# A change to a kernel

A Trainium2 kernel in Tile. Each change is traced through the code before it is run; then its result is given, and at the end why.

## The inputs

From the reference program:

~~~python
D_MODEL = 1024
BATCH = 1
SEQ = 512
DEPTH = 1
DEC_BATCH = 8
DEC_SEQ = 8
PAST_LEN = 4096
PAGE_SIZE = 128
M_HEADS = 4
M_HEAD_DIM = 128
M_WIDTH = M_HEADS * M_HEAD_DIM
M_CONV = 4
M_CHUNK = 64
R_HEADS = 8
R_HEAD_DIM = 64
R_WIDTH = R_HEADS * R_HEAD_DIM
R_DECAY_LORA = 64
R_A_LORA = 64
R_GATE_LORA = 128
R_COLS = 3 * R_WIDTH + R_DECAY_LORA + R_A_LORA + R_GATE_LORA
D_FF = 2816
F_CONV = 3
PLE_DIM = 256
EPS = 1e-6
GN_EPS = 64e-5
M_QK = 0
M_V = 2 * M_WIDTH
M_O = 3 * M_WIDTH
M_I = 4 * M_WIDTH
M_F = M_I + M_HEADS
M_END = M_F + M_HEADS
R_START = M_END
R_END = R_START + R_COLS
G_START = R_END
N_IN = G_START + 2 * D_MODEL
RC_R = 0
RC_K = R_WIDTH
RC_V = 2 * R_WIDTH
RC_W = 3 * R_WIDTH
RC_A = RC_W + R_DECAY_LORA
RC_G = RC_A + R_A_LORA
kernel_name = "mlstm_rwkv7_gated_hybrid_step"
_first_inputs = setup_inputs
_narrow_inputs = setup_inputs
~~~

The reference program's inputs, by name, type and shape:

~~~text
x_prompt: float32 [1, 512, 1024]
x_sample: float32 [8, 8, 1024]
state_mlstm_conv: float32 [1, 8, 3, 1024]
state_mlstm_C: float32 [1, 8, 4, 128, 128]
state_mlstm_n: float32 [1, 8, 4, 128]
state_mlstm_m: float32 [1, 8, 4]
state_rwkv_shift: float32 [1, 8, 1792]
state_rwkv_S: float32 [1, 8, 8, 64, 64]
state_ffn_conv: float32 [1, 8, 2, 2816]
p_prompt: float32 [1, 1, 512, 256]
p_sample: float32 [1, 8, 8, 256]
norm1_g: float32 [1, 1024]
w_in: float32 [1, 1024, 5896]
m_conv_w: float32 [1, 4, 1024]
m_conv_b: float32 [1, 1024]
m_i_bias: float32 [1, 4]
m_f_bias: float32 [1, 4]
m_norm_g: float32 [1, 512]
w_branch_m: float32 [1, 512, 1024]
r_mix: float32 [1, 1792]
r_w0: float32 [1, 512]
r_w2: float32 [1, 64, 512]
r_a0: float32 [1, 512]
r_a2: float32 [1, 64, 512]
r_g2: float32 [1, 128, 512]
r_kk: float32 [1, 512]
r_ka: float32 [1, 512]
r_rk: float32 [1, 8, 64]
r_ln_g: float32 [1, 512]
r_ln_b: float32 [1, 512]
w_branch_r: float32 [1, 512, 1024]
w_out: float32 [1, 1024, 1024]
norm2_g: float32 [1, 1024]
f_up: float32 [1, 1024, 5632]
f_conv_w: float32 [1, 3, 2816]
f_conv_b: float32 [1, 2816]
f_down: float32 [1, 2816, 1024]
ple_norm_g: float32 [1, 1024]
ple_gate_w: float32 [1, 1024, 1024]
ple_proj: float32 [1, 256, 1024]
final_norm_g: float32 [1024]
~~~

## The kernel

This version passes the check below. Parts that the changes do not touch are left out, as marked.

~~~python
import math
import numpy as np
import concourse.bass as bass
from concourse import mybir
F32 = mybir.dt.float32
F32R = mybir.dt.float32r
AF = mybir.ActivationFunctionType
ALU = mybir.AluOpType
AX = mybir.AxisListType
PSUM = bass.MemoryType.PSUM
DRAM = bass.MemoryType.DRAM
P = 128
D = 1024
TP = 512
NB = 8
TS = 8
T = TP + NB * TS
HF = T // 2
KD = D // P
NFF = 22
RT = 14
EPS = 1e-6
GN_EPS = 64e-5
KSC = 128.0 ** -0.5
DEC = math.exp(-0.5)
PLAN = ("r0 m0 g0 g1 g2 r1 m1 g3 g4 g5 r2 m2 g6 g7 g8 m3 r3 g9 g10 g11 g12 g13 g14 g15").split()
VEC = {}
# ... lines 28 to 35 left out
NV = _n
CST = {}
# ... lines 38 to 42 left out
NC_ = _n
def constants():
    c = np.zeros((P, NC_), np.float32)
    def put(name, a):
        c[:a.shape[0], CST[name]:CST[name] + a.shape[1]] = a
# ... lines 48 to 71 left out
def build(tc, nc, I, O):
    from contextlib import ExitStack
    V, S, G, TE, SY = nc.vector, nc.scalar, nc.gpsimd, nc.tensor, nc.sync
    st0 = ExitStack()
    def pool(stack, name, bufs=1, space=None, **kw):
        if space is not None:
            kw["space"] = space
        return stack.enter_context(tc.tile_pool(name=name, bufs=bufs, **kw))
    with st0:
        cp = pool(st0, "const")
        wp = pool(st0, "wts")
        ps = pool(st0, "ps", space=PSUM)
        dr = pool(st0, "dram", space=DRAM)
        def bank(tag="m", name="pm"):
            return ps.tile([P, 512], F32, tag=tag, name=name, bufs=4)
        vec = cp.tile([P, NV], F32, name="vec")
        cst = cp.tile([P, NC_], F32, name="cst")
        def vcol(name, k=0, rows=P):
            return vec[0:rows, VEC[name] + k:VEC[name] + k + 1]
        def cc(name, w=P, rows=P, off=0):
            a = CST[name] + off
            return cst[0:rows, a:a + w]
        ident = cc("ident")
        ones = cc("ones")
        def wload(src, nk, m=P):
            wr = wp.tile([P, 4, P], F32, tag="wr", name="wr", bufs=4)
            wh = wp.tile([P, 4, P], F32R, tag="wh", name="wh", bufs=3)
            wl = wp.tile([P, 4, P], F32R, tag="wl", name="wl", bufs=3)
            SY.dma_start(wr[:, 0:nk, 0:m], src)
            S.copy(wh[:, 0:nk, 0:m], wr[:, 0:nk, 0:m])
            V.tensor_tensor(wl[:, 0:nk, 0:m], wr[:, 0:nk, 0:m], wh[:, 0:nk, 0:m], ALU.subtract)
            return wh, wl
        def mm3(pss, wh, wl, j, m, xh, xl, start, stop):
            for hf in range(2):
                TE.matmul(pss[hf][0:m, 0:HF], wh[:, j, 0:m], xh[:, hf * HF:(hf + 1) * HF], start=start, stop=False)
            for hf in range(2):
                TE.matmul(pss[hf][0:m, 0:HF], wh[:, j, 0:m], xl[:, hf * HF:(hf + 1) * HF], start=False, stop=False)
            for hf in range(2):
                TE.matmul(pss[hf][0:m, 0:HF], wl[:, j, 0:m], xh[:, hf * HF:(hf + 1) * HF], start=False, stop=stop)
        def dense(src, xs, m=P):
            pss = [bank("d", "pd") for _ in range(2)]
            n = len(xs)
            for k0 in range(0, n, 4):
                nk = min(4, n - k0)
                wh, wl = wload(src[:, k0:k0 + nk, :], nk, m)
                for j in range(nk):
                    k = k0 + j
                    mm3(pss, wh, wl, j, m, xs[k][0], xs[k][1], k == 0, k == n - 1)
            return pss
        def split(pl, tag, src, bufs=1, scale=None):
            xh = pl.tile([P, T], F32R, tag=tag + "h", name=tag + "h", bufs=bufs)
            xl = pl.tile([P, T], F32R, tag=tag + "l", name=tag + "l", bufs=bufs)
            S.copy(xh, src)
            V.tensor_tensor(xl, src, xh, ALU.subtract)
            return xh, xl
        def token_blocks():
            return [(w, slice(w * P, (w + 1) * P), P) for w in range(4)] + [(4, slice(TP, T), 64)]
        nhalf = cp.tile([P, 1], F32, name="nhalf")
        G.memset(nhalf, -0.5)
        def inv_sqrt(t, n):
            G.tensor_tensor(t, t, nhalf[0:t.shape[0], :].to_broadcast([t.shape[0], n]), ALU.pow)
        def to_rows(pl, cols, g, tag):
            bc = pl.tile([P, 5, P], F32, tag=tag, name="bc")
            S.copy(bc.rearrange("p w (g x) -> p w g x", g=g), cols.unsqueeze(3).to_broadcast([P, 5, g, P // g]))
            a, b = bank(), bank()
            for w, c, n in token_blocks():
                o = a[:, c] if w < 4 else b[:, 0:64]
                TE.transpose(o, bc[0:n, w, :], ident[0:n, 0:n])
            return a, b
        def rms_scale(pl, sq_tiles):
            pm = bank()
            n = len(sq_tiles)
            cols = pl.tile([P, 5, 1], F32, tag="rsc", name="rsc")
            G.memset(cols, 1.0)
            for w, c, m in token_blocks():
                for i, sq in enumerate(sq_tiles):
                    TE.matmul(pm[0:m, w:w + 1], sq[:, c], ones[:, 0:1], start=i == 0, stop=i == n - 1)
            V.tensor_scalar(cols[:, 0:4, 0], pm[:, 0:4], 1.0 / D, EPS, ALU.mult, ALU.add)
            V.tensor_scalar(cols[0:64, 4, :], pm[0:64, 4:5], 1.0 / D, EPS, ALU.mult, ALU.add)
            inv_sqrt(cols[:, :, 0], 5)
            return to_rows(pl, cols, 1, "rsb")
        def scale_rows(out, x, g, rs):
            V.scalar_tensor_tensor(out[:, 0:TP], x[:, 0:TP], g, rs[0], ALU.mult, ALU.mult)
            V.scalar_tensor_tensor(out[:, TP:T], x[:, TP:T], g, rs[1][:, 0:64], ALU.mult, ALU.mult)
        def evac_pad(dst, pss, pre):
            S.copy(dst[:, pre:pre + HF], pss[0][:, 0:HF])
            S.copy(dst[:, pre + HF:pre + TP], pss[1][:, 0:TP - HF])
            d = dst[:, pre + TP:pre + TP + NB * (pre + TS)].rearrange("p (b x) -> p b x", b=NB)
            S.copy(d[:, :, pre:pre + TS], pss[1][:, TP - HF:HF].rearrange("p (b x) -> p b x", b=NB))
        def smp(t, pre):
            return t[:, pre + TP:pre + TP + NB * (pre + TS)].rearrange("p (b x) -> p b x", b=NB)
# ... lines 163 to 166 left out
        d_pp = [dr.tile([P, T], F32, name=f"d_pp{m}") for m in range(8)]
        d_th = [dr.tile([P, T], F32, name=f"d_th{m}") for m in range(16)]
        d_y = [dr.tile([P, T], F32, name=f"d_y{m}") for m in range(8)]
        def sum_squares(pl, xt):
            acc = pl.tile([P, T], F32, tag="acc", name="acc")
            for k in range(KD):
                if k == 0:
                    V.tensor_tensor(acc, xt[0], xt[0], ALU.mult)
                else:
                    sq = pl.tile([P, T], F32, tag="sq", name="sq", bufs=2)
                    S.activation(sq, xt[k], AF.Square)
                    V.tensor_tensor(acc, acc, sq, ALU.add)
            return acc
        with ExitStack() as stn:
# ... lines 181 to 183 left out
            for k in range(2):
                pt = npool.tile([P, T], F32, name=f"pe{k}")
                SY.dma_start(pt, I["pe"][k])
                pts.append(pt)
            xt = []
            for k in range(KD):
                t = npool.tile([P, T], F32, name=f"x{k}")
                SY.dma_start(t, I["x"][k])
                xt.append(t)
                if k == 0:
                    SY.dma_start(cst, I["cst"])
                    SY.dma_start(vec, I["vec"])
            for k in range(2):
                pes.append(split(npool, f"pes{k}", pts[k]))
            rs = rms_scale(npool, [sum_squares(npool, xt)])
            for k in range(KD):
                xn = npool.tile([P, T], F32, tag="xnf", name="xnf", bufs=2)
                scale_rows(xn, xt[k], vcol("norm1_g", k), rs)
                xs1.append(split(xpool, f"xa{k}", xn))
            for m in range(8):
                pss = dense(I["ple_proj"][m], pes)
                t = npool.tile([P, T], F32, tag="ppo", name="ppo", bufs=2)
# ... lines 206 to 210 left out
        rp = pool(stR, "rwkv")
        def zeroed(pl, shape, name, val=0.0, dt=F32):
            t = pl.tile(shape, dt, name=name)
            G.memset(t, val)
            return t
        stm = mp.tile([P, KD, 24], F32, name="stm")
        SY.dma_start(stm, I["st_mconv"])
        sts = rp.tile([P, RT, NB], F32, name="sts")
        SY.dma_start(sts, I["st_shift"])
        m0 = mp.tile([4, NB], F32, name="m0")
        SY.dma_start(m0, I["st_m"])
        o_mconv = mp.tile([P, KD, 27], F32, name="o_mconv")
        o_shift = rp.tile([P, RT, 9], F32, name="o_shift")
        dv = cp.tile([P, 64], F32, name="dv")
# ... lines 225 to 233 left out
        V.tensor_scalar(oka, vec[:, VEC["r_ka"]:VEC["r_ka"] + 4], -0.5, 1.0, ALU.mult, ALU.add)
        nkk_v = dv[:, 30:34]
        V.tensor_scalar(nkk_v, vec[:, VEC["r_kk"]:VEC["r_kk"] + 4], -1.0, None, ALU.mult)
        hng = dv[:, 34:38]
        V.tensor_scalar(hng, vec[:, VEC["m_norm_g"]:VEC["m_norm_g"] + 4], 0.5, None, ALU.mult)
        def r_tile(j, tag, bufs=1):
            pss = dense(I["w_in"][j], xs1)
            zr = rp.tile([P, 585], F32, tag="zr", name="zr", bufs=2)
# ... lines 242 to 247 left out
            tm = rp.tile([P, 584], F32, tag="zt", name="zt", bufs=1)
            S.activation(tm, zr[:, 1:585], AF.Copy, scale=omix[:, j:j + 1])
            xm = rp.tile([P, T], F32, tag=tag, name=tag, bufs=bufs)
# ... lines 251 to 260 left out
        rmask = rp.tile([P, T], F32, name="rmask")
# ... lines 262 to 264 left out
        NPP = 1
        QS = [zeroed(rp, [P, 2, 5, 64], f"QS_{i}") for i in range(NPP)]
        TS_ = [zeroed(rp, [P, 2, 4, 64], f"TS_{i}") for i in range(NPP)]
        WP = [zeroed(rp, [P, 592], f"WP_{i}", 1.0) for i in range(NPP)]
        YT = [zeroed(rp, [P, 5, P], f"YT_{i}") for i in range(NPP)]
        SD = [zeroed(rp, [P, P], f"SD_{i}") for i in range(2)]
        S0D = zeroed(rp, [P, NB, P], "S0D")
        def rwkv_pair(p):
            pb = p % NPP
            xr = r_tile(p, "xr")
            xk = r_tile(4 + p, "xk")
            xv = r_tile(8 + p, "xv")
            S0C = rp.tile([P, NB, 64], F32, tag="S0C", name="S0C")
            SY.dma_start(S0C, I["st_S"][p])
            for h in range(2):
                SY.dma_start(S0D[64 * h:64 * h + 64, :, 64 * h:64 * h + 64], I["st_S"][p, 64 * h:64 * h + 64])
            lw = rp.tile([P, P], F32, tag="lw", name="lw")
            SY.dma_start(lw, I["lora_wa"][:, p * P:(p + 1) * P])
            lg = rp.tile([P, P], F32, tag="lg", name="lg")
            SY.dma_start(lg, I["lora_g"][:, p * P:(p + 1) * P])
            def lora(w, rows, x, fn):
                for hf in range(2):
                    pm = bank()
                    TE.matmul(pm[:, 0:HF], w[rows, :], x[rows, hf * HF:(hf + 1) * HF], start=True, stop=True)
                    fn(pm[:, 0:HF], slice(hf * HF, (hf + 1) * HF))
            sp = rp.tile([P, T], F32, tag="t1", name="sp")
            lora(lw, slice(0, 64), xwa, lambda pm, c: S.activation(sp[:, c], pm, AF.Tanh, bias=hw0[:, p:p + 1], scale=0.5))
            V.tensor_scalar(sp, sp, 1.0, None, ALU.add)
            cs = rp.tile([P, T], F32, tag="t2", name="cs")
            V.tensor_tensor_scan(cs, rmask, sp, 0.0, ALU.mult, ALU.add)
            tha = rp.tile([P, T], F32, tag="t3", name="tha")
            lora(lw, slice(64, 128), xwa, lambda pm, c: S.activation(tha[:, c], pm, AF.Tanh, bias=ha0[:, p:p + 1], scale=0.5))
            W = WP[pb]
            Wp = W[:, 0:520].rearrange("p (c x) -> p c x", c=8)
            Ws = W[:, 520:592].rearrange("p (c x) -> p c x", c=8)
            sc = -0.5 * DEC
            S.activation(Wp[:, :, 1:65], cs[:, 0:TP].rearrange("p (c x) -> p c x", c=8), AF.Exp, scale=sc)
            S.activation(Ws[:, :, 1:9], cs[:, TP:T].rearrange("p (c x) -> p c x", c=8), AF.Exp, scale=sc)
            winv = rp.tile([P, T], F32, tag="t4", name="winv")
            S.activation(winv, cs, AF.Exp, scale=-sc)
            sq = rp.tile([P, T], F32, tag="t2", name="sq")
            S.activation(sq, xk, AF.Square, scale=vcol("r_kk", p))
            nkk = rp.tile([P, T], F32, tag="t5", name="nkk")
            pm = bank()
            kc = rp.tile([P, 5, 2], F32, tag="kc", name="kc")
            G.memset(kc, 1.0)
            for w, c, m in token_blocks():
                TE.matmul(pm[0:m, 2 * w:2 * w + 2], sq[:, c], cc("bones")[:, 0:128:64], start=True, stop=True)
            V.tensor_scalar(kc[:, 0:4, :], pm[:, 0:8].rearrange("p (w g) -> p w g", g=2), 1e-24, None, ALU.max)
            V.tensor_scalar(kc[0:64, 4, :], pm[0:64, 8:10], 1e-24, None, ALU.max)
            inv_sqrt(kc.rearrange("p w g -> p (w g)"), 10)
            scale_rows(nkk, xk, nkk_v[:, p:p + 1], to_rows(rp, kc, 2, "t2"))
            AR = rp.tile([P, 9 * P], F32, tag="AR", name="AR")
            BK = rp.tile([P, 9 * P], F32, tag="BK", name="BK")
            def slots(t, inner):
                a = t[:, 0:1024].rearrange("p (i s x) -> p i s x", i=4, s=4)
                return (a[:, :, 1:3, :] if inner else a[:, :, 0:4:3, :]), t[:, 1024 + 64 * inner:1024 + 64 * inner + 64]
            def pr(t):
                return t[:, 0:TP].rearrange("p (i s x) -> p i s x", i=4, s=2)
            def Wv(o):
                return W[:, 0:520].rearrange("p (i s x) -> p i s x", i=4, s=2)[:, :, :, o:o + 64], Ws[:, :, o:o + 8]
            def put(t, inner, a, b, bs=None):
                d, ds = slots(t, inner)
                V.tensor_tensor(d, pr(a), b if bs is not None else pr(b), ALU.mult)
                if bs is None:
                    V.tensor_tensor(ds, a[:, TP:T], b[:, TP:T], ALU.mult)
                else:
                    V.tensor_tensor(ds.rearrange("p (b x) -> p b x", b=NB), a[:, TP:T].rearrange("p (b x) -> p b x", b=NB), bs, ALU.mult)
            w1, w1s = Wv(1)
            w0, w0s = Wv(0)
            put(AR, 0, xr, w1, w1s)
            put(AR, 1, nkk, w0, w0s)
            na = rp.tile([P, T], F32, tag="t2", name="na")
            V.tensor_scalar(na, tha, -0.5, -0.5, ALU.mult, ALU.add)
            V.tensor_tensor(na, na, winv, ALU.mult)
            put(BK, 1, nkk, na)
            k2 = rp.tile([P, T], F32, tag="t1", name="k2")
            S.activation(k2, tha, AF.Identity, scale=hka[:, p:p + 1], bias=oka[:, p:p + 1])
            V.tensor_tensor(k2, k2, xk, ALU.mult)
            put(BK, 0, k2, winv)
            bon = rp.tile([P, T], F32, tag="bon", name="bon")
            V.scalar_tensor_tensor(bon, xr, vcol("r_rk", p), k2, ALU.mult, ALU.mult)
            for hf in range(2):
                c = slice(hf * HF, (hf + 1) * HF)
                pm = bank()
                TE.matmul(pm[:, 0:HF], cc("bones"), bon[:, c], start=True, stop=True)
                V.tensor_tensor(bon[:, c], pm[:, 0:HF], xv[:, c], ALU.mult)
            G0 = rp.tile([P, 2, 5, P], F32, tag="G0", name="G0")
            G1 = rp.tile([P, 2, 4, P], F32, tag="G1", name="G1")
            def gmat(out, h, c):
                r = slice(64 * h, 64 * h + 64)
                TE.matmul(out, BK[r, c * P:(c + 1) * P], AR[r, c * P:(c + 1) * P], start=True, stop=True)
            for par in range(2):
                for h in range(2):
                    pm = bank()
                    for i in range(4):
                        gmat(pm[:, i * P:(i + 1) * P], h, 2 * i + par)
                    Gd = (G0, G1)[par]
                    mk = cc(f"mk{par}").unsqueeze(1).to_broadcast([P, 4, P])
                    V.tensor_tensor(Gd[:, h, 0:4, :], pm.rearrange("p (i x) -> p i x", i=4), mk, ALU.mult)
            for h in range(2):
                pm = bank()
                gmat(pm[:, 0:P], h, 8)
                V.tensor_tensor(G0[:, h, 4, :], pm[:, 0:P], cc("mk2"), ALU.mult)
            sn = dr.tile([72, 256], F32, tag="sn", name="sn", bufs=2)
            sq_ = dr.tile([72, 256], F32, tag="sq", name="sqd", bufs=2)
            stt_ = dr.tile([72, 256], F32, tag="st", name="std", bufs=2)
            def view(t, par, blk):
                n, g0 = (10, 0) if par == 0 else (8, 40)
                return t[g0:g0 + 4 * n].rearrange("(g b) (s t) -> b s g t", b=4, s=16)[blk]
# ... lines 375 to 380 left out
            Nt = rp.tile([72, 16, 16], F32, tag="Z", name="Nt")
            SY.dma_start(Nt, sn.rearrange("q (s t) -> q s t", s=16))
            Qd = rp.tile([72, 16, 16], F32, tag="Qd", name="Qd")
            G.memset(Qd, 0.0)
            G.memset(Qd.rearrange("q s t -> q (s t)")[:, 0:256:17], 1.0)
            prd = rp.tile([72, 256], F32, tag="Z2", name="prd")
# ... lines 387 to 390 left out
            Td = rp.tile([72, 16, 16], F32, tag="Td", name="Td")
# ... lines 392 to 394 left out
            Q, TT = QS[pb], TS_[pb]
            X1 = rp.tile([P, 8, 64], F32, tag="Z2", name="X1")
# ... lines 397 to 416 left out
                    o = base + 32 * u
                    Gd = (G0, G1)[par]
                    G.tensor_copy(X1[o:o + 16].rearrange("p (h i) x -> p h i x", h=2)[:, :, :, 32 * u + 16:32 * u + 32],
                                  Gd[o:o + 16, :, 0:4, o + 16:o + 32])
            def each(fn):
                for n in range(8):
                    for par in range(2):
                        fn(n, n // 4, n % 4, par, 64 * (1 - par))
            pz = bank().rearrange("p (n x) -> p n x", n=8)
            each(lambda n, h, i, par, b: TE.matmul(pz[b:b + 64, n, :], X1[b:b + 64, n, :], TT[b:b + 64, h, i, :], start=True, stop=True))
            Z = rp.tile([P, 8, 64], F32, tag="Z", name="Z")
            S.copy(Z, pz)
            pq = bank().rearrange("p (n x) -> p n x", n=8)
            each(lambda n, h, i, par, b: TE.matmul(pq[b:b + 64, n, :], Z[b:b + 64, n, :], Q[b:b + 64, h, i, :], start=True, stop=True))
            pt = bank().rearrange("p (n x) -> p n x", n=16)
            each(lambda n, h, i, par, b: TE.matmul(pt[b:b + 32, n, :], Q[b:b + 32, h, i, 0:32], Z[b:b + 32, n, 0:32], start=True, stop=True))
            V.tensor_tensor(Q[:, :, 0:4, :], Q[:, :, 0:4, :], pq.rearrange("p (h i) x -> p h i x", h=2), ALU.add)
            for par in range(2):
                b = 64 * (1 - par)
                V.tensor_tensor(TT[b:b + 32, :, :, 0:32], TT[b:b + 32, :, :, 0:32],
                                pt[b:b + 32, 0:8, :].rearrange("p (h i) x -> p h i x", h=2), ALU.add)
            pz = bank().rearrange("p (n x) -> p n x", n=16)
            each(lambda n, h, i, par, b: TE.matmul(pz[b + 32:b + 64, n, :], (G0, G1)[par][b:b + 32, h, i, b + 32:b + 64],
                                                   TT[b:b + 32, h, i, 0:32], start=True, stop=True))
            Z2 = rp.tile([P, 8, 32], F32, tag="Z2", name="Z2")
            for par in range(2):
                b = 64 * (1 - par)
                S.copy(Z2[b + 32:b + 64], pz[b + 32:b + 64, 0:8, :])
            pq = bank().rearrange("p (n x) -> p n x", n=16)
            each(lambda n, h, i, par, b: TE.matmul(pq[b:b + 32, n, :], Z2[b + 32:b + 64, n, :], Q[b + 32:b + 64, h, i, 32:64], start=True, stop=True))
            for par in range(2):
                b = 64 * (1 - par)
                S.copy(Q[b:b + 32, :, 0:4, 32:64], pq[b:b + 32, 0:8, :].rearrange("p (h i) x -> p h i x", h=2))
            BT = rp.tile([P, 9, P], F32, tag="BT", name="BT")
            for c0 in (0, 4, 8):
                pm = bank()
                n = min(4, 9 - c0)
                for c in range(c0, c0 + n):
                    TE.transpose(pm[:, (c - c0) * P:(c - c0 + 1) * P], BK[:, c * P:(c + 1) * P], ident)
                S.copy(BT[:, c0:c0 + n, :], pm[:, 0:n * P].rearrange("p (c x) -> p c x", c=n))
            UV = rp.tile([P, 9, P], F32, tag="UV", name="UV")
            pm = bank()
            for w in range(4):
                TE.transpose(pm[:, w * P:(w + 1) * P], xv[:, w * P:(w + 1) * P], ident)
            pmv = pm.rearrange("p (w x) -> p w x", w=4)
            S.copy(UV[0:64, 0:8:2, :], pmv[0:64])
            S.copy(UV[64:128, 1:8:2, :], pmv[64:128])
            pm = bank()
            TE.transpose(pm[0:64, 0:P], xv[:, TP:T], ident)
            S.copy(UV[0:64, 8, :], pm[0:64, 0:P])
            Y = YT[pb]
            for c in range(9):
                par = c % 2
                i = c // 2
                Gd = (G0, G1)[par]
                hi = 64 * (1 - par)
                lo = 64 * par
                px = bank()[:, 0:P]
                if c == 8:
                    ARM = rp.tile([P, 1088], F32, tag="BK", name="ARM")
                    G.memset(ARM, 0.0)
                    av = ARM.rearrange("p (b x) -> p b x", b=NB)[:, :, 0:P].rearrange("p b (s x) -> p s b x", s=2)[:, :, :, 0:8]
                    V.tensor_copy(av, AR[:, 1024:1152].rearrange("p (s b x) -> p s b x", s=2, b=NB))
                    for b in range(NB):
                        TE.matmul(px, ARM[:, b * P:(b + 1) * P], S0D[:, b, :], start=b == 0, stop=b == NB - 1)
                elif c > 0:
                    TE.matmul(px, AR[:, c * P:(c + 1) * P], SD[c % 2], start=True, stop=True)
                Xs = rp.tile([P, P], F32, tag="Xs", name="Xs", bufs=2)
                for h in range(2):
                    f = slice(64 * h, 64 * h + 64)
                    TE.matmul(px[hi:hi + 64, f], Gd[lo:lo + 64, h, i, hi:hi + 64], UV[lo:lo + 64, c, f], start=c == 0, stop=True, skip_group_check=c > 0)
                xr_ = slice(hi, hi + 64) if c == 0 else slice(0, P)
                V.tensor_copy(Xs[xr_, :], px[xr_, :])
                pu = bank()[:, 0:P]
                for h in range(2):
                    f = slice(64 * h, 64 * h + 64)
                    TE.matmul(pu[hi:hi + 64, f], Q[hi:hi + 64, h, i, :], Xs[hi:hi + 64, f], start=True, stop=True)
                S.copy(UV[hi:hi + 64, c, :], pu[hi:hi + 64, :])
                py = bank()[:, 0:P]
                for h in range(2):
                    f = slice(64 * h, 64 * h + 64)
                    TE.matmul(py[lo:lo + 64, f], Gd[:, h, i, lo:lo + 64], UV[:, c, f], start=True, stop=True)
                if c == 0:
                    V.tensor_copy(Y[lo:lo + 64, i, :], py[lo:lo + 64, :])
                else:
                    V.tensor_tensor(Y[lo:lo + 64, i, :], py[lo:lo + 64, :], Xs[lo:lo + 64, :], ALU.add)
                if c < 8:
                    pS = bank()[:, 0:P]
                    TE.matmul(pS, BT[:, c, :], UV[:, c, :], start=True, stop=True)
                    if c == 7:
                        Sn = rp.tile([P, 64], F32, tag="So", name="So")
                    else:
                        Sn = SD[(c + 1) % 2]
                    wl = W[:, c * 65 + 64:c * 65 + 65]
                    if c > 0:
                        SW = rp.tile([P, P], F32, tag="SW", name="SW", bufs=2)
                        S.activation(SW, SD[c % 2], AF.Copy, scale=wl)
                    for h in range(2):
                        f = slice(64 * h, 64 * h + 64)
                        o = Sn[f, f] if c < 7 else Sn[f, :]
                        if c == 0:
                            V.tensor_scalar(o, pS[f, f], wl[f], None, ALU.mult)
                        else:
                            V.scalar_tensor_tensor(o, pS[f, f], wl[f], SW[f, f], ALU.mult, ALU.add)
                    if c == 7:
                        SY.dma_start(O["o_S_p"][p], Sn)
                else:
                    pS = bank()
                    for h in range(2):
                        f = slice(64 * h, 64 * h + 64)
                        UVM = rp.tile([P, NB, 64], F32, tag=f"t{4 + h}", name="UVM")
                        V.tensor_tensor(UVM, UV[:, 8, f].unsqueeze(1).to_broadcast([P, NB, 64]),
                                        cc("bmask", 8).unsqueeze(2).to_broadcast([P, NB, 64]), ALU.mult)
                        TE.matmul(pS[f, :], BT[:, 8, f], UVM, start=True, stop=True)
                    pv = pS.rearrange("p (b x) -> p b x", b=NB)
                    V.tensor_tensor(S0C, S0C, pv, ALU.add)
                    V.tensor_tensor(S0C, S0C, Ws[:, :, 8:9].to_broadcast([P, NB, 64]), ALU.mult)
                    SY.dma_start(O["o_S_s"][p], S0C)
            Yg = Y.rearrange("p w (h x) -> p (w h) x", h=2)
            s1 = rp.tile([P, 10], F32, tag="s1", name="s1")
# ... lines 537 to 539 left out
            yq = rp.tile([P, 10, 64], F32, tag="t3", name="yq")
            S.activation(yq, Yg, AF.Square)
            s2 = rp.tile([P, 10], F32, tag="s2", name="s2")
            V.tensor_reduce(s2, yq, AX.X, ALU.add)
            V.tensor_scalar(s2, s2, 1.0 / 64, GN_EPS, ALU.mult, ALU.add)
            inv_sqrt(s2, 10)
            V.tensor_tensor(Yg, Yg, s2.unsqueeze(2).to_broadcast([P, 10, 64]), ALU.mult)
            yc = rp.tile([P, T], F32, tag="yc", name="yc")
            pm = bank()
            for w in range(4):
                TE.transpose(pm[:, w * P:(w + 1) * P], Y[:, w, :], ident)
            S.activation(yc[:, 0:TP], pm, AF.Identity, scale=vcol("r_ln_g", p), bias=vcol("r_ln_b", p))
            pm = bank()
            TE.transpose(pm[:, 0:64], Y[0:64, 4, :], ident[0:64, 0:64])
            S.activation(yc[:, TP:T], pm[:, 0:64], AF.Identity, scale=vcol("r_ln_g", p), bias=vcol("r_ln_b", p))
            V.tensor_tensor(yc, yc, bon, ALU.add)
            lora(lg, slice(0, P), xgd, lambda pm, c: V.tensor_tensor(yc[:, c], pm, yc[:, c], ALU.mult))
            SY.dma_start(d_y[4 + p], yc)
        rowm = mp.tile([4, T], F32, tag="kt", name="rowm")
        G.memset(rowm, 1.0)
        G.memset(rowm[:, 0:1], 0.0)
        G.memset(rowm[:, TP:T].rearrange("p (b x) -> p b x", b=NB)[:, :, 0], 0.0)
        rown = mp.tile([4, T], F32, tag="hn", name="rown")
# ... lines 563 to 565 left out
        RQ = zeroed(mp, [P, T], "RQ")
        Mrow = mp.tile([4, T], F32, name="Mrow")
        colt = mp.tile([P, 5, 4, 4], F32, name="colt")
        s0b = mp.tile([P, 32], F32, name="s0b")
        V1 = [zeroed(mp, [P, 5, 129], f"V1_{i}", 1.0) for i in range(1)]
        def mlstm_rows():
            pss = dense(I["w_if"], xs1, 64)
            def row(name):
                return mp.tile([4, T], F32, tag=name, name=name)
            def srow(t):
                return t[:, TP:T].rearrange("p (b x) -> p b x", b=NB)
            li, xf, bc, t1, t2 = row("q"), row("k"), row("og"), row("zy"), row("zth")
            for hf in range(2):
                c = slice(hf * HF, (hf + 1) * HF)
# ... lines 580 to 583 left out
            S.activation(t1, t1, AF.Ln, bias=1.0)
            V.scalar_tensor_tensor(t2, xf, 0.0, t1, ALU.min, ALU.subtract)
            V.tensor_tensor_scan(bc, rowm, t2, 0.0, ALU.mult, ALU.add)
            a = RQ[0:4, :]
            V.tensor_tensor(a, li, bc, ALU.subtract)
# ... lines 589 to 591 left out
            V.tensor_tensor_scan(Mrow, rown, t1, 0.0, ALU.add, ALU.max)
            V.tensor_tensor(t2, bc, Mrow, ALU.add)
            S.activation(RQ[64:68, :], t2, AF.Exp, scale=-1.0)
            mo = mp.tile([4, 9], F32, name="mo")
            V.tensor_copy(mo[:, 0:1], t2[:, TP - 1:TP])
            V.tensor_copy(mo[:, 1:9], srow(t2)[:, :, TS - 1])
            SY.dma_start(O["o_m"], mo)
            m0b = m0.unsqueeze(2).to_broadcast([4, NB, TS])
# ... lines 600 to 606 left out
            s0 = mp.tile([4, NB], F32, name="s0")
            V.tensor_tensor(s0, m0, mT.rearrange("p b x -> p (b x)"), ALU.subtract)
            S.activation(s0, s0, AF.Exp)
            s0x = mp.tile([4, 4, NB], F32, name="s0x")
# ... lines 611 to 625 left out
        def qk_tile(j, tag):
            pss = dense(I["w_in"][RT + j], xs1)
            z = mp.tile([P, 603], F32, tag="zq", name="zq", bufs=2)
# ... lines 629 to 634 left out
            y = mp.tile([P, 600], F32, tag="zy", name="zy", bufs=1)
            def w(i):
                return vcol("m_conv_w", 8 * i + j)
# ... lines 638 to 640 left out
            th = mp.tile([P, 600], F32, tag="zth", name="zth", bufs=1)
            S.activation(th, y, AF.Tanh, scale=0.5)
            o = mp.tile([P, T], F32, tag=tag, name=tag, bufs=1)
            V.scalar_tensor_tensor(o[:, 0:TP], th[:, 0:TP], 1.0, y[:, 0:TP], ALU.add, ALU.mult)
            def sv(t):
                return t[:, TP:600].rearrange("p (b x) -> p b x", b=NB)[:, :, 3:11]
            def sv2(t):
                return t[:, TP:600].rearrange("p (b x) -> p b x", b=NB)
# ... lines 649 to 651 left out
        def mlstm_head(h):
# ... lines 653 to 655 left out
            v = mp.tile([P, T], F32, tag="zy", name="v", bufs=1)
            for hf in range(2):
                S.copy(v[:, hf * HF:(hf + 1) * HF], pss[hf][:, 0:HF])
            Vt = V1[0]
            pm = bank()
            for w in range(4):
                TE.transpose(pm[:, w * P:(w + 1) * P], v[:, w * P:(w + 1) * P], ident)
            S.copy(Vt[:, 0:4, 0:P], pm.rearrange("p (w x) -> p w x", w=4))
            pm = bank()
            TE.transpose(pm[0:64, 0:P], v[:, TP:T], ident)
            S.copy(Vt[0:64, 4, 0:P], pm[0:64, 0:P])
            C0 = mp.tile([P, NB, 129], F32, tag="C0", name="C0")
            SY.dma_start(C0, I["st_C"][h])
            pss = dense(I["w_in"][RT + 12 + h], xs1)
            og = mp.tile([P, T], F32, tag="og", name="og", bufs=1)
# ... lines 671 to 673 left out
            TE.matmul(pM, cc("sel", P, 4, P * h), Mrow[:, 0:TP], start=True, stop=True)
            Pj = []
            Eall = mp.tile([P, 1280], F32, tag="E", name="E")
            for j in range(4):
                n = TP - j * P
                pS = bank()
                TE.matmul(pS[:, 0:n], k[:, j * P:(j + 1) * P], q[:, j * P:TP], start=True, stop=True)
                E = Eall[:, P * (4 * j - j * (j - 1) // 2):P * (4 * j - j * (j - 1) // 2) + n]
                S.activation(E, pM[:, j * P:TP], AF.Exp, scale=-1.0, bias=colt[:, j, 0, h:h + 1])
                G.affine_select(E[:, 0:P], E[:, 0:P], [[1, P]], ALU.is_ge, 0.0, base=0, channel_multiplier=-1)
                V.scalar_tensor_tensor(E, pS[:, 0:n], 0.25 * KSC, E, ALU.mult, ALU.mult)
                Pj.append(E)
            pM = bank()
            TE.matmul(pM[0:64, 0:64], cc("sel", 64, 4, P * h), Mrow[:, TP:T], start=True, stop=True)
            pS = bank()
            TE.matmul(pS[0:64, 0:64], k[:, TP:T], q[:, TP:T], start=True, stop=True)
            Es = mp.tile([64, 64], F32, tag="Es", name="Es")
            V.tensor_tensor(Es, pM[0:64, 0:64], cc("msmp", 64, 64), ALU.add)
            S.activation(Es, Es, AF.Exp, scale=-1.0, bias=colt[0:64, 4, 0, h:h + 1])
            V.scalar_tensor_tensor(Es, pS[0:64, 0:64], 0.25 * KSC, Es, ALU.mult, ALU.mult)
            pn = [bank(), bank()]
            outs = []
            for i in range(4):
                o = pn[i // 2][:, (i % 2) * 129:(i % 2) * 129 + 129]
                for j in range(i + 1):
                    TE.matmul(o, Pj[j][:, (i - j) * P:(i - j + 1) * P], Vt[:, j, :], start=j == 0, stop=j == i)
                outs.append(o)
            pi = bank()
            QM = mp.tile([P, NB * 72], F32, tag="hn", name="QM")
            G.memset(QM, 0.0)
            G.tensor_copy(QM.rearrange("p (b x) -> p b x", b=NB)[:, :, 0:8], q[:, TP:T].rearrange("p (b x) -> p b x", b=NB))
            for b in range(NB):
                TE.matmul(pi[0:64, 0:129], QM[:, b * 64:b * 64 + 64], C0[:, b, :], start=b == 0, stop=b == NB - 1)
            hs = mp.tile([64, 129], F32, tag="hs", name="hs")
            S.activation(hs, pi[0:64, 0:129], AF.Copy, scale=colt[0:64, 4, 1, h:h + 1])
            pI = bank()
            TE.matmul(pI[0:64, 0:129], Es, Vt[0:64, 4, :], start=True, stop=True)
            V.tensor_tensor(hs, hs, pI[0:64, 0:129], ALU.add)
            outs.append(hs)
            hn = mp.tile([P, 5, P], F32, tag="hn", name="hn")
            st6 = mp.tile([P, 5, 6], F32, tag="st6", name="st6")
            mv = mp.tile([P, 5, 2], F32, tag="mv", name="mv")
            r = mp.tile([P, 5], F32, tag="hr", name="hr")
            sc = mp.tile([P, 5], F32, tag="hsc", name="hsc")
            for i in range(5):
                n = P if i < 4 else 64
                V.bn_stats(st6[0:n, i, :], outs[i][:, 0:P])
                V.bn_aggr(mv[0:n, i, :], st6[0:n, i, :])
                S.activation(r[0:n, i:i + 1], outs[i][:, 128:129], AF.Abs)
            for rows, i0, i1 in ((slice(0, P), 0, 4), (slice(0, 64), 4, 5)):
                rr, ss = r[rows, i0:i1], sc[rows, i0:i1]
# ... lines 725 to 732 left out
            for i in range(5):
                n = P if i < 4 else 64
                S.activation(hn[0:n, i, :], outs[i][:, 0:P], AF.Identity, scale=sc[0:n, i:i + 1], bias=r[0:n, i:i + 1])
            pm = bank()
            for w in range(4):
# ... lines 738 to 744 left out
            kt = mp.tile([P, 5, P], F32, tag="kt", name="kt")
# ... lines 746 to 754 left out
            for j in range(4):
                TE.matmul(pc[:, 0:129], kt[:, j, :], Vt[:, j, :], start=j == 0, stop=j == 3)
            co = mp.tile([P, 129], F32, tag="co", name="co")
            S.copy(co, pc[:, 0:129])
            SY.dma_start(O["o_C_p"][h], co)
            VM = mp.tile([64, NB, 129], F32, tag="E", name="VM")
            V.tensor_tensor(VM, Vt[0:64, 4, :].unsqueeze(1).to_broadcast([64, NB, 129]),
                            cc("bmask", 8, 64).unsqueeze(2).to_broadcast([64, NB, 129]), ALU.mult)
            V.tensor_tensor(C0, C0, s0b[:, 8 * h:8 * h + 8].unsqueeze(2).to_broadcast([P, NB, 129]), ALU.mult)
# ... lines 764 to 769 left out
        def gate(i):
            pss = dense(I["w_in"][RT + 16 + 8 * (i % 2) + i // 2], xs1)
            th = mp.tile([P, T], F32, tag="gst", name="gst", bufs=2)
            for hf in range(2):
                S.activation(th[:, hf * HF:(hf + 1) * HF], pss[hf][:, 0:HF], AF.Tanh, scale=0.5)
            SY.dma_start(d_th[i], th)
# ... lines 776 to 783 left out
        with ExitStack() as stG:
            gp = pool(stG, "gates", reuse_waits="tile")
            ys = []
            for k in range(8):
                y = gp.tile([P, T], F32, tag="yin", name="yin", bufs=2)
                SY.dma_start(y, d_y[k])
                ys.append(split(gp, f"y{k}", y))
            hmx, yrx = ys[0:4], ys[4:8]
            for m in range(8):
                acc = []
                for ab, xs in ((0, hmx), (1, yrx)):
                    pss = dense(I["w_br"][m, :, 4 * ab:4 * ab + 4, :], xs)
                    th = gp.tile([P, T], F32, tag="th", name="th", bufs=4)
                    SY.dma_start(th, d_th[2 * m + ab])
                    for hf in range(2):
                        c = slice(hf * HF, (hf + 1) * HF)
                        V.scalar_tensor_tensor(th[:, c], th[:, c], 1.0, pss[hf][:, 0:HF], ALU.add, ALU.mult)
                    acc.append(th)
                V.tensor_tensor(acc[0], acc[0], acc[1], ALU.add)
                xh = mg_pool.tile([P, T], F32R, name=f"mgh{m}")
                xl = mg_pool.tile([P, T], F32R, name=f"mgl{m}")
                S.activation(xh, acc[0], AF.Copy, scale=0.5)
                V.scalar_tensor_tensor(xl, acc[0], 0.5, xh, ALU.mult, ALU.subtract)
                mgs.append((xh, xl))
        stA.close()
        stF = ExitStack()
        rpool = pool(stF, "res", reuse_waits="tile")
        x1 = []
        def norm_split(xt, gname, tag):
            rs = rms_scale(fp, [sum_squares(fp, xt)])
            r = []
            for k in range(KD):
                xn = fp.tile([P, T], F32, tag="sq", name="xnf", bufs=2)
                scale_rows(xn, xt[k], vcol(gname, k), rs)
                r.append(split(xn_pool, f"xb{k}", xn))
            return r
        for m in range(8):
            x = rpool.tile([P, T], F32, name=f"res{m}")
            SY.dma_start(x, I["x"][m])
            pss = dense(I["w_out"][m], mgs)
            for hf in range(2):
                c = slice(hf * HF, (hf + 1) * HF)
                V.tensor_tensor(x[:, c], x[:, c], pss[hf][:, 0:HF], ALU.add)
            x1.append(x)
        stx.close()
        xn_pool = pool(stF, "xn2", reuse_waits="tile")
        fp = pool(stF, "ffn", reuse_waits="tile")
        xs2 = norm_split(x1, "norm2_g", "xb")
        stf = fp.tile([P, NFF, 16], F32, name="stf")
        SY.dma_start(stf, I["st_fconv"])
        o_f = fp.tile([P, NFF, 18], F32, name="o_f")
        def up(j):
            pss = dense(I["f_up"][j], xs2)
            u = fp.tile([P, 594], F32, tag="u", name="u", bufs=2)
# ... lines 838 to 843 left out
            y = fp.tile([P, 592], F32, tag="y", name="y", bufs=2)
            def w(i):
                return vcol("f_conv_w", NFF * i + j)
# ... lines 847 to 851 left out
            ac = fp.tile([P, T], F32, tag="ac", name="ac", bufs=2)
# ... lines 853 to 867 left out
        for m in range(8):
            pss = dense(I["ple_gate"][m], xs3)
            th = fp.tile([P, T], F32, tag="ac", name="gth", bufs=2)
            for hf in range(2):
                S.activation(th[:, hf * HF:(hf + 1) * HF], pss[hf][:, 0:HF], AF.Tanh, scale=0.5)
            pp = fp.tile([P, T], F32, tag="pp", name="pp", bufs=3)
# ... lines 874 to 877 left out
        for k in range(KD):
            scale_rows(x1[k], x1[k], vcol("final_norm_g", k), rs)
            SY.dma_start(O["o_y"][k], x1[k])
        stF.close()
OUTS = {
# ... lines 883 to 885 left out
def pack(i):
    f = np.float32
    a = {k: np.asarray(v) for k, v in i.items()}
    def cm(p, s, n):
        t = np.concatenate([p.reshape(TP, n), s.reshape(NB * TS, n)], 0).T
        return np.ascontiguousarray(t.reshape(n // P, P, T))
    def wpk(w):
        k, m = w.shape
        return np.ascontiguousarray(w.reshape(k // P, P, m // P, P).transpose(2, 1, 0, 3))
# ... lines 895 to 924 left out
    C = a["state_mlstm_C"][0].transpose(1, 2, 0, 3)
    n = a["state_mlstm_n"][0].transpose(1, 2, 0)[..., None]
    o["st_C"] = np.ascontiguousarray(np.concatenate([C, n], -1))
    S = a["state_rwkv_S"][0].reshape(NB, 4, 2, 64, 64)
# ... lines 929 to 934 left out
    def conv(t, n, w):
        t = t.transpose(1, 0, 2).reshape(n, 1 + NB, w).transpose(1, 2, 0)
        return np.ascontiguousarray(t[0:1][None]), np.ascontiguousarray(t[1:][None])
# ... lines 938 to 951 left out
def kernel(**inputs):
    import concourse.bacc as _bacc
    import concourse.tile as _tile
    from concourse.bass_utils import run_bass_kernel_spmd as _run
    arrays = pack(inputs)
    nc = _bacc.Bacc("TRN2", target_bir_lowering=False, num_devices=1)
    I = {k: nc.dram_tensor("i_" + k, v.shape, F32, kind="ExternalInput").ap() for k, v in arrays.items()}
    O = {k: nc.dram_tensor(k, s, F32, kind="ExternalOutput").ap() for k, s in OUTS.items()}
    with _tile.TileContext(nc) as tc:
        build(tc, nc, I, O)
    r = _run(nc, [{"i_" + k: v for k, v in arrays.items()}], core_ids=[0])
    return unpack({k: r.results[0][k] for k in OUTS})
~~~

## The check

Each version is built for the chip and then run in the instruction-level simulator with its race detector on. The run must end, and the outputs must be finite and agree with the reference within bounds. A version can fail by a data race, a semaphore race, a deadlock, NaN or inf, wrong values, a read of memory that it has not written, or a refusal by the build. The simulator fills memory that was never written with NaN and refuses most reads of bytes that still belong to an earlier tile. Tile gives a tile its slot at its first write; tiles of one tag take their slots in the order in which the code first writes them, while other ready work may be reordered; a deadlock over slots is found when the kernel is built. The race detector takes semaphore waits and drains, with what follows from them, as order. Queue order serves between TensorE's matmuls and transposes, except in the row-tile case below; on another engine it does not order a compute instruction's write after an earlier compute instruction's read, whatever the distance. It also counts as data races, when nothing orders them, two engines on one PSUM bank and 32-partition quadrant, reads included; two matmuls from different row tiles of one tiling mode into one bank and quadrant; and two Pool instructions in which different Q7 cores both read or both write the same 16 partitions, the cores being counted from each operand's start partition. A wait on an engine's compute instruction covers its earlier compute instructions. Most reads of SBUF or PSUM bytes last written under another tensor's name are refused, padding included.

## Change 1, to the kernel above

~~~diff
--- before.py
+++ after.py
@@ -82,8 +82,9 @@
         wp = pool(st0, "wts")
         ps = pool(st0, "ps", space=PSUM)
         dr = pool(st0, "dram", space=DRAM)
+        nbufs = {"d": 4, "r": 2, "m": 2}
         def bank(tag="m", name="pm"):
-            return ps.tile([P, 512], F32, tag=tag, name=name, bufs=4)
+            return ps.tile([P, 512], F32, tag=tag, name=name, bufs=nbufs[tag])
         vec = cp.tile([P, NV], F32, name="vec")
         cst = cp.tile([P, NC_], F32, name="cst")
         def vcol(name, k=0, rows=P):
@@ -130,10 +131,10 @@
         G.memset(nhalf, -0.5)
         def inv_sqrt(t, n):
             G.tensor_tensor(t, t, nhalf[0:t.shape[0], :].to_broadcast([t.shape[0], n]), ALU.pow)
-        def to_rows(pl, cols, g, tag):
+        def to_rows(pl, cols, g, tag, pt="m"):
             bc = pl.tile([P, 5, P], F32, tag=tag, name="bc")
             S.copy(bc.rearrange("p w (g x) -> p w g x", g=g), cols.unsqueeze(3).to_broadcast([P, 5, g, P // g]))
-            a, b = bank(), bank()
+            a, b = bank(pt), bank(pt)
             for w, c, n in token_blocks():
                 o = a[:, c] if w < 4 else b[:, 0:64]
                 TE.transpose(o, bc[0:n, w, :], ident[0:n, 0:n])
@@ -284,7 +285,7 @@
             SY.dma_start(lg, I["lora_g"][:, p * P:(p + 1) * P])
             def lora(w, rows, x, fn):
                 for hf in range(2):
-                    pm = bank()
+                    pm = bank("r")
                     TE.matmul(pm[:, 0:HF], w[rows, :], x[rows, hf * HF:(hf + 1) * HF], start=True, stop=True)
                     fn(pm[:, 0:HF], slice(hf * HF, (hf + 1) * HF))
             sp = rp.tile([P, T], F32, tag="t1", name="sp")
@@ -305,7 +306,7 @@
             sq = rp.tile([P, T], F32, tag="t2", name="sq")
             S.activation(sq, xk, AF.Square, scale=vcol("r_kk", p))
             nkk = rp.tile([P, T], F32, tag="t5", name="nkk")
-            pm = bank()
+            pm = bank("r")
             kc = rp.tile([P, 5, 2], F32, tag="kc", name="kc")
             G.memset(kc, 1.0)
             for w, c, m in token_blocks():
@@ -313,7 +314,7 @@
             V.tensor_scalar(kc[:, 0:4, :], pm[:, 0:8].rearrange("p (w g) -> p w g", g=2), 1e-24, None, ALU.max)
             V.tensor_scalar(kc[0:64, 4, :], pm[0:64, 8:10], 1e-24, None, ALU.max)
             inv_sqrt(kc.rearrange("p w g -> p (w g)"), 10)
-            scale_rows(nkk, xk, nkk_v[:, p:p + 1], to_rows(rp, kc, 2, "t2"))
+            scale_rows(nkk, xk, nkk_v[:, p:p + 1], to_rows(rp, kc, 2, "t2", "r"))
             AR = rp.tile([P, 9 * P], F32, tag="AR", name="AR")
             BK = rp.tile([P, 9 * P], F32, tag="BK", name="BK")
             def slots(t, inner):
@@ -346,7 +347,7 @@
             V.scalar_tensor_tensor(bon, xr, vcol("r_rk", p), k2, ALU.mult, ALU.mult)
             for hf in range(2):
                 c = slice(hf * HF, (hf + 1) * HF)
-                pm = bank()
+                pm = bank("r")
                 TE.matmul(pm[:, 0:HF], cc("bones"), bon[:, c], start=True, stop=True)
                 V.tensor_tensor(bon[:, c], pm[:, 0:HF], xv[:, c], ALU.mult)
             G0 = rp.tile([P, 2, 5, P], F32, tag="G0", name="G0")
@@ -356,14 +357,14 @@
                 TE.matmul(out, BK[r, c * P:(c + 1) * P], AR[r, c * P:(c + 1) * P], start=True, stop=True)
             for par in range(2):
                 for h in range(2):
-                    pm = bank()
+                    pm = bank("r")
                     for i in range(4):
                         gmat(pm[:, i * P:(i + 1) * P], h, 2 * i + par)
                     Gd = (G0, G1)[par]
                     mk = cc(f"mk{par}").unsqueeze(1).to_broadcast([P, 4, P])
                     V.tensor_tensor(Gd[:, h, 0:4, :], pm.rearrange("p (i x) -> p i x", i=4), mk, ALU.mult)
             for h in range(2):
-                pm = bank()
+                pm = bank("r")
                 gmat(pm[:, 0:P], h, 8)
                 V.tensor_tensor(G0[:, h, 4, :], pm[:, 0:P], cc("mk2"), ALU.mult)
             sn = dr.tile([72, 256], F32, tag="sn", name="sn", bufs=2)
@@ -422,46 +423,46 @@
                 for n in range(8):
                     for par in range(2):
                         fn(n, n // 4, n % 4, par, 64 * (1 - par))
-            pz = bank().rearrange("p (n x) -> p n x", n=8)
+            pz = bank("r").rearrange("p (n x) -> p n x", n=8)
             each(lambda n, h, i, par, b: TE.matmul(pz[b:b + 64, n, :], X1[b:b + 64, n, :], TT[b:b + 64, h, i, :], start=True, stop=True))
             Z = rp.tile([P, 8, 64], F32, tag="Z", name="Z")
             S.copy(Z, pz)
-            pq = bank().rearrange("p (n x) -> p n x", n=8)
+            pq = bank("r").rearrange("p (n x) -> p n x", n=8)
             each(lambda n, h, i, par, b: TE.matmul(pq[b:b + 64, n, :], Z[b:b + 64, n, :], Q[b:b + 64, h, i, :], start=True, stop=True))
-            pt = bank().rearrange("p (n x) -> p n x", n=16)
+            pt = bank("r").rearrange("p (n x) -> p n x", n=16)
             each(lambda n, h, i, par, b: TE.matmul(pt[b:b + 32, n, :], Q[b:b + 32, h, i, 0:32], Z[b:b + 32, n, 0:32], start=True, stop=True))
             V.tensor_tensor(Q[:, :, 0:4, :], Q[:, :, 0:4, :], pq.rearrange("p (h i) x -> p h i x", h=2), ALU.add)
             for par in range(2):
                 b = 64 * (1 - par)
                 V.tensor_tensor(TT[b:b + 32, :, :, 0:32], TT[b:b + 32, :, :, 0:32],
                                 pt[b:b + 32, 0:8, :].rearrange("p (h i) x -> p h i x", h=2), ALU.add)
-            pz = bank().rearrange("p (n x) -> p n x", n=16)
+            pz = bank("r").rearrange("p (n x) -> p n x", n=16)
             each(lambda n, h, i, par, b: TE.matmul(pz[b + 32:b + 64, n, :], (G0, G1)[par][b:b + 32, h, i, b + 32:b + 64],
                                                    TT[b:b + 32, h, i, 0:32], start=True, stop=True))
             Z2 = rp.tile([P, 8, 32], F32, tag="Z2", name="Z2")
             for par in range(2):
                 b = 64 * (1 - par)
                 S.copy(Z2[b + 32:b + 64], pz[b + 32:b + 64, 0:8, :])
-            pq = bank().rearrange("p (n x) -> p n x", n=16)
+            pq = bank("r").rearrange("p (n x) -> p n x", n=16)
             each(lambda n, h, i, par, b: TE.matmul(pq[b:b + 32, n, :], Z2[b + 32:b + 64, n, :], Q[b + 32:b + 64, h, i, 32:64], start=True, stop=True))
             for par in range(2):
                 b = 64 * (1 - par)
                 S.copy(Q[b:b + 32, :, 0:4, 32:64], pq[b:b + 32, 0:8, :].rearrange("p (h i) x -> p h i x", h=2))
             BT = rp.tile([P, 9, P], F32, tag="BT", name="BT")
             for c0 in (0, 4, 8):
-                pm = bank()
+                pm = bank("r")
                 n = min(4, 9 - c0)
                 for c in range(c0, c0 + n):
                     TE.transpose(pm[:, (c - c0) * P:(c - c0 + 1) * P], BK[:, c * P:(c + 1) * P], ident)
                 S.copy(BT[:, c0:c0 + n, :], pm[:, 0:n * P].rearrange("p (c x) -> p c x", c=n))
             UV = rp.tile([P, 9, P], F32, tag="UV", name="UV")
-            pm = bank()
+            pm = bank("r")
             for w in range(4):
                 TE.transpose(pm[:, w * P:(w + 1) * P], xv[:, w * P:(w + 1) * P], ident)
             pmv = pm.rearrange("p (w x) -> p w x", w=4)
             S.copy(UV[0:64, 0:8:2, :], pmv[0:64])
             S.copy(UV[64:128, 1:8:2, :], pmv[64:128])
-            pm = bank()
+            pm = bank("r")
             TE.transpose(pm[0:64, 0:P], xv[:, TP:T], ident)
             S.copy(UV[0:64, 8, :], pm[0:64, 0:P])
             Y = YT[pb]
@@ -471,7 +472,7 @@
                 Gd = (G0, G1)[par]
                 hi = 64 * (1 - par)
                 lo = 64 * par
-                px = bank()[:, 0:P]
+                px = bank("r")[:, 0:P]
                 if c == 8:
                     ARM = rp.tile([P, 1088], F32, tag="BK", name="ARM")
                     G.memset(ARM, 0.0)
@@ -487,12 +488,12 @@
                     TE.matmul(px[hi:hi + 64, f], Gd[lo:lo + 64, h, i, hi:hi + 64], UV[lo:lo + 64, c, f], start=c == 0, stop=True, skip_group_check=c > 0)
                 xr_ = slice(hi, hi + 64) if c == 0 else slice(0, P)
                 V.tensor_copy(Xs[xr_, :], px[xr_, :])
-                pu = bank()[:, 0:P]
+                pu = bank("r")[:, 0:P]
                 for h in range(2):
                     f = slice(64 * h, 64 * h + 64)
                     TE.matmul(pu[hi:hi + 64, f], Q[hi:hi + 64, h, i, :], Xs[hi:hi + 64, f], start=True, stop=True)
                 S.copy(UV[hi:hi + 64, c, :], pu[hi:hi + 64, :])
-                py = bank()[:, 0:P]
+                py = bank("r")[:, 0:P]
                 for h in range(2):
                     f = slice(64 * h, 64 * h + 64)
                     TE.matmul(py[lo:lo + 64, f], Gd[:, h, i, lo:lo + 64], UV[:, c, f], start=True, stop=True)
@@ -501,7 +502,7 @@
                 else:
                     V.tensor_tensor(Y[lo:lo + 64, i, :], py[lo:lo + 64, :], Xs[lo:lo + 64, :], ALU.add)
                 if c < 8:
-                    pS = bank()[:, 0:P]
+                    pS = bank("r")[:, 0:P]
                     TE.matmul(pS, BT[:, c, :], UV[:, c, :], start=True, stop=True)
                     if c == 7:
                         Sn = rp.tile([P, 64], F32, tag="So", name="So")
@@ -521,7 +522,7 @@
                     if c == 7:
                         SY.dma_start(O["o_S_p"][p], Sn)
                 else:
-                    pS = bank()
+                    pS = bank("r")
                     for h in range(2):
                         f = slice(64 * h, 64 * h + 64)
                         UVM = rp.tile([P, NB, 64], F32, tag=f"t{4 + h}", name="UVM")
@@ -545,11 +546,11 @@
             inv_sqrt(s2, 10)
             V.tensor_tensor(Yg, Yg, s2.unsqueeze(2).to_broadcast([P, 10, 64]), ALU.mult)
             yc = rp.tile([P, T], F32, tag="yc", name="yc")
-            pm = bank()
+            pm = bank("r")
             for w in range(4):
                 TE.transpose(pm[:, w * P:(w + 1) * P], Y[:, w, :], ident)
             S.activation(yc[:, 0:TP], pm, AF.Identity, scale=vcol("r_ln_g", p), bias=vcol("r_ln_b", p))
-            pm = bank()
+            pm = bank("r")
             TE.transpose(pm[:, 0:64], Y[0:64, 4, :], ident[0:64, 0:64])
             S.activation(yc[:, TP:T], pm[:, 0:64], AF.Identity, scale=vcol("r_ln_g", p), bias=vcol("r_ln_b", p))
             V.tensor_tensor(yc, yc, bon, ALU.add)
@@ -691,13 +692,6 @@
             V.tensor_tensor(Es, pM[0:64, 0:64], cc("msmp", 64, 64), ALU.add)
             S.activation(Es, Es, AF.Exp, scale=-1.0, bias=colt[0:64, 4, 0, h:h + 1])
             V.scalar_tensor_tensor(Es, pS[0:64, 0:64], 0.25 * KSC, Es, ALU.mult, ALU.mult)
-            pn = [bank(), bank()]
-            outs = []
-            for i in range(4):
-                o = pn[i // 2][:, (i % 2) * 129:(i % 2) * 129 + 129]
-                for j in range(i + 1):
-                    TE.matmul(o, Pj[j][:, (i - j) * P:(i - j + 1) * P], Vt[:, j, :], start=j == 0, stop=j == i)
-                outs.append(o)
             pi = bank()
             QM = mp.tile([P, NB * 72], F32, tag="hn", name="QM")
             G.memset(QM, 0.0)
@@ -709,6 +703,13 @@
             pI = bank()
             TE.matmul(pI[0:64, 0:129], Es, Vt[0:64, 4, :], start=True, stop=True)
             V.tensor_tensor(hs, hs, pI[0:64, 0:129], ALU.add)
+            pn = [bank(), bank()]
+            outs = []
+            for i in range(4):
+                o = pn[i // 2][:, (i % 2) * 129:(i % 2) * 129 + 129]
+                for j in range(i + 1):
+                    TE.matmul(o, Pj[j][:, (i - j) * P:(i - j + 1) * P], Vt[:, j, :], start=j == 0, stop=j == i)
+                outs.append(o)
             outs.append(hs)
             hn = mp.tile([P, 5, P], F32, tag="hn", name="hn")
             st6 = mp.tile([P, 5, 6], F32, tag="st6", name="st6")
~~~

### Trace

**Step 1. The diff in order.**
- `nbufs = {"d": 4, "r": 2, "m": 2}` and `bufs=nbufs[tag]`: PSUM tag "d" keeps 4 slots, "m" falls from 4 to 2, and a new tag "r" gets 2.
- `to_rows(..., pt="m")`: its two banks take their tag from an argument.
- In `rwkv_pair`, every shown `bank()` becomes `bank("r")`: lora, kc, bon, the Gram matrices, pz/pq/pt, BT, UV, the chain px/pu/py/pS, the final transposes. The `to_rows` call there passes "r".
- In `mlstm_head`, the `pn`/`outs` block moves from before `pi` to after the `pI` add into `hs`.

**Step 2. PSUM space.** Each tile is `[P, 512]` F32, which is 2048 bytes per partition, one bank. Slots are 4 + 2 + 2 = 8, so 8 x 2048 = 16384 bytes, exactly the 16 KiB of a partition. Before the change "d" and "m" took 4 + 4 = 8, which already filled PSUM, so no other PSUM tag can hide in the omitted lines. A hidden caller can only name "d" or "m", and both are keys of `nbufs`. The space fits.

**Step 3. Names.** `nbufs` is bound before `bank` is first called. In `to_rows` the new parameter `pt` is a string used only in `bank(pt)`. The tile called `pt` in `rwkv_pair` is local to that function. No clash.

**Step 4. Does `rms_scale` hold three "m" banks at once?** `pm` takes slot 0 and is read by two `V.tensor_scalar` calls into `cols`. `inv_sqrt` and the copy to `bc` follow, then the transposes into a and b. a can take slot 1; b takes slot 0 once `pm` is released, and `pm`'s last reader is the `cols` write on which the transposes depend anyway. a and b then stay live through eight `scale_rows` calls. Between them the code writes only `xn` and `split` tiles, which need no bank. `norm_split` has the same shape. Peak two.

**Step 5. First half of `rwkv_pair`.** lora writes one `pm`, evacuates it through `fn`, and goes on: two trips, two slots. In the kc stage, `pm` is read into `kc`, then `to_rows(rp, kc, 2, "t2", "r")` needs two banks, as in step 4. The bon loop and the six Gram banks each have their matmuls followed by one V read. For par=1, h=0 the bank waits on the V read of an earlier Gram bank, which needs no later bank. Nothing loops back.

**Step 6. The inverse stage, where two results are held.** The first `pz` sits in slot A and is freed by `S.copy(Z, pz)`. `pq` goes to slot B, reading Z. `pt` is issued before `pq` is read; it needs slot A, and it reads Z, so `pz` is already copied. The V adds read `pq`, then `pt`. The second `pz` takes B after the `Q` add and reads `TT`, which `pt` updated. The second `pq` takes A after both `pt` reads; the `pt` reads precede it in the data flow too. Does the Q add wait on something behind a later bank? Its write of `Q[:, :, 0:4, :]` follows the `pt` matmuls that read Q, and those hold slot A, already free. No cycle.

**Step 7. The chain, by hand.** c=0: `px` in A, read by `V.tensor_copy(Xs...)`; `pu` in B, read by `S.copy(UV...)`; `py` in A after the Xs copy; `pS` in B after the UV copy. `py` reads UV, so it follows the `pu` copy already. c=4: `px` takes A after the Y add of c=3, and its operand `SD[0]` comes from the c=3 `pS` read. The Y add needs `py` and `Xs` only. c=8: `px` accumulates over b=0..7, then `pu`, `py`, then the whole-bank `pS`, read by the S0C add. Its two matmuls need `UVM` tiles under t4 and t5, which are not PSUM. At most two banks live.

**Step 8. Does accumulation survive on recycled banks?** The Trainium skill's PSUM page says `first_mm` clears written bits over the bank and the quadrants written. For c>0 the first `px` matmul has `start=True` over all 128 partitions; the two with `start=c == 0` false then add onto set bits. For c=8, `start=b == 0` does this. For c=0 each half is a lone start=True group. So a former tenant's bits cannot be added to.

**Step 9. Row tiles and bank reuse.** lora uses rows 0-63 and 64-127; gmat alternates the same way, h=0 and h=1. Could a new tenant from another row tile overlap an old one in the same bank? Each new tile waits on the old tile's release, which covers all its accessors including the V or S reader, and that reader waited on the old matmuls. h=0 and h=1 banks live together sit in different slots. Ordered by semaphore, so this does not rest on TensorE queue order. Reader versus writer collisions on one bank are closed by the same release.

**Step 10. `mlstm_head` with two "m" slots, up to `Es`.** The long `pM` (its `bank()` line is left out) is live over four trips, each with one `pS`. `pM` in A; `pS` j=0 in B, freed by `V.scalar_tensor_tensor(E, pS...)`; j=1..3 reuse B. The E activations read `pM` and no `pS`, so even if j=1 waited for `pM`'s slot, the four activations could finish first. Then the sample `pM` and `pS` take two slots and are both read by V into `Es`; the `pM` read does not need the `pS` slot.

**Step 11. The moved block.** Old order held pn[0], pn[1], pi, pI: four banks, which two slots could not hold, since `pn` is read late. New order: `pi` is written, read by `S.activation(hs, pi...)`; `pI` needs `Es`, is read by the V add; then pn[0] and pn[1] take both freed slots. Operands at the new place: `Pj` views lie in `Eall`, whose tag "E" is next taken by `VM`, after the block; `Vt` is unchanged; `outs` gets o for i=0..3 before `outs.append(hs)`, so outs[4] is still `hs`. i=1 starts a group in the bank where i=0's group has stopped, so cleared bits harm nothing.

**Step 12. Tag "hn".** `QM` is still first written before `hn` and last read by the `pi` matmuls, which no longer sit behind `pn`. `hn` waits for that; `pi` needs no `hn`. No cycle.

**Step 13. After `pn`.** Both banks stay held through bn_stats, the Abs reads and the Identity activations into `hn`. The next printed `pm = bank()` comes after those. Lines 725-732 lie between and are left out; the code around them works on `r`, `sc`, `mv`. Lines 611-625, 738-744, 746-754 and 764-769 are also unseen; nothing printed shows a third live "m" bank there.

**Step 14. Weighing.** Two tags of two slots match the two-bank peaks in both streams, and moving `pn` removes the one printed four-bank hold. The riskiest new access is the first write of pn[1], which takes the last "m" slot; `V.tensor_tensor(hs, hs, pI[0:64, 0:129], ALU.add)` frees it without depending on `pn`. The remaining risk is an unseen hold of three banks. The forecast is that the build finds no cycle and the outputs agree.

Verdict before the run: it passes the check (chance of passing: 90 in 100).

### Result

The version passed the check.

## Why change 1 passed

A near version deadlocked:

~~~text
DeadlockException: Deadlock detected!
Tile C0_3150 (needed by I-3151, InstDMACopy from kernel.py::669) is waiting for a slot of tag 'C0' (without tag= or offset=, a tile's tag is its name) of pool 'mlstm' (bufs=1); all of that tag's slots are held by C0_1746.
Tile pm_1856 (needed by I-1860, InstMatmult from kernel.py::707) is waiting for a slot of tag 'm' of pool 'ps' (bufs=2); all of that tag's slots are held by pm_1844, pm_1845.
Tile hn_1873 (needed by I-1909, InstActivation from kernel.py::736) is waiting for a slot of tag 'hn' (without tag= or offset=, a tile's tag is its name) of pool 'mlstm' (bufs=1); all of that tag's slots are held by QM_1857.
[cut]
~~~

From that version to this one:

~~~diff
--- before.py
+++ after.py
@@ -693,11 +693,4 @@
             S.activation(Es, Es, AF.Exp, scale=-1.0, bias=colt[0:64, 4, 0, h:h + 1])
             V.scalar_tensor_tensor(Es, pS[0:64, 0:64], 0.25 * KSC, Es, ALU.mult, ALU.mult)
-            pn = [bank(), bank()]
-            outs = []
-            for i in range(4):
-                o = pn[i // 2][:, (i % 2) * 129:(i % 2) * 129 + 129]
-                for j in range(i + 1):
-                    TE.matmul(o, Pj[j][:, (i - j) * P:(i - j + 1) * P], Vt[:, j, :], start=j == 0, stop=j == i)
-                outs.append(o)
             pi = bank()
             QM = mp.tile([P, NB * 72], F32, tag="hn", name="QM")
@@ -711,4 +704,11 @@
             TE.matmul(pI[0:64, 0:129], Es, Vt[0:64, 4, :], start=True, stop=True)
             V.tensor_tensor(hs, hs, pI[0:64, 0:129], ALU.add)
+            pn = [bank(), bank()]
+            outs = []
+            for i in range(4):
+                o = pn[i // 2][:, (i % 2) * 129:(i % 2) * 129 + 129]
+                for j in range(i + 1):
+                    TE.matmul(o, Pj[j][:, (i - j) * P:(i - j + 1) * P], Vt[:, j, :], start=j == 0, stop=j == i)
+                outs.append(o)
             outs.append(hs)
             hn = mp.tile([P, 5, P], F32, tag="hn", name="hn")
~~~

It holds because, at the changed lines, no "m" bank is held across the request for a third. The tightest place is `mlstm_head`: with `"m": 2`, `pn = [bank(), bank()]` takes both slots and keeps them until the `AF.Identity` activations write `hn`. In the passing order `pi` has by then been read into `hs` by `S.activation(hs, pi[0:64, 0:129], ...)`, and `pI` by `V.tensor_tensor(hs, hs, pI[0:64, 0:129], ALU.add)`. Neither read depends on `pn`, so both slots come free.

The near version differs only in writing the `pn` block before `pi`. Its message shows the cycle. `pm_1856`, needed by matmul I-1860, waits for tag 'm', held by `pm_1844` and `pm_1845`; by the order of the code these are likely `pi` and the two `pn` banks. I-1909, likely the first activation into `hn`, waits for tag 'hn', held by `QM_1857`. `QM` is last read by the `pi` matmuls, and `pn` is last read by those activations, so each side waits on the other. `C0_3150` is likely the next head queueing behind.

The rule, from the message and the stated slot behaviour: a tile waits until its tag has a free slot. The "r" tag keeps to two banks in the printed `rwkv_pair`.

On a chip. No chip run of this version is shown, and a pass in the simulator leaves that open.

The trace in hindsight. The forecast was right. Step 11 decided it, with step 12 supplying the other half of the cycle: `QM` holds "hn" until the `pi` matmuls have run. One count is false. Step 11 says "Old order held pn[0], pn[1], pi, pI: four banks", and step 14 repeats "four-bank hold". `pi` is read into `hs` without needing `pI`, so the old order has to hold three at once; the near run stopped at that third bank, before `pI`. Two slots are too few either way. Step 13 and the `pM` allocation in step 10 rested on left-out lines; the pass settles that no unseen hold of a third "m" bank deadlocks.

To carry over. When a PSUM tag's slots are cut, count the banks that must be live together, and follow what each bank's last reader waits for, including slots of SBUF tags that it shares with another tile.
